# A change to a kernel

A Trainium2 kernel in Tile for eight cores. Each change is traced through the code before it is run; then its result is given, and at the end why.

## The reference

~~~python
import jax, jax.numpy as jnp
from jax import lax
import numpy as np
D_MODEL = 1024
BATCH = 1
SEQ = 512
DEPTH = 2
N_MIXERS = 2
N_A = (DEPTH + 1) // 2
N_B = DEPTH // 2
HG_EXPAND = 128
HG_HEADS = D_MODEL // 128
HG_FDIM = HG_HEADS * HG_EXPAND
HG_VDIM = D_MODEL // HG_HEADS
HG_CHUNK = 64
FOX_HEAD_DIM = 64
FOX_HEADS = D_MODEL // FOX_HEAD_DIM
FOX_BLOCK = 128
D_FF = 4 * D_MODEL
N_MOD = 6
EPS = 1e-6
kernel_name = "hybrid_hgrn2_fox_adaln_block"
def rmsnorm(x, w):
    xf = x.astype(jnp.float32)
    y = xf * lax.rsqrt(jnp.mean(xf * xf, axis=-1, keepdims=True) + EPS)
    return (y * w.astype(jnp.float32)).astype(x.dtype)
def modulate(x, w, shift, scale):
    return rmsnorm(x, w) * (1 + scale[:, None, :]) + shift[:, None, :]
def hgrn2_mixer(h, w_in, w_out, lb, gn_w):
    B, S, _ = h.shape
    H, dk, dv, C = HG_HEADS, HG_EXPAND, HG_VDIM, HG_CHUNK
    N = S // C
    proj = h @ w_in
    q, fz, i, g = jnp.split(proj, [HG_FDIM, 2 * HG_FDIM, 2 * HG_FDIM + D_MODEL], axis=-1)
    q = jax.nn.silu(q.astype(jnp.float32))
    lbf = lb.astype(jnp.float32)
    logf = jnp.logaddexp(jnp.log(lbf), jnp.log1p(-lbf) + jax.nn.log_sigmoid(fz.astype(jnp.float32)))
    k = -jnp.expm1(logf)
    v = i.astype(jnp.float32)
    def to_chunks(t, d):
        return t.reshape(B, N, C, H, d).transpose(1, 0, 3, 2, 4)
    qc, kc, gc, vc = to_chunks(q, dk), to_chunks(k, dk), to_chunks(logf, dk), to_chunks(v, dv)
    causal = jnp.tril(jnp.ones((C, C), dtype=bool))
    def step(state, inp):
        qb, kb, gb, vb = inp
        G = jnp.cumsum(gb, axis=2)
        diff = G[:, :, :, None, :] - G[:, :, None, :, :]
        decay = jnp.exp(jnp.where(causal[:, :, None], diff, -jnp.inf))
        A = jnp.einsum('bhtk,bhsk,bhtsk->bhts', qb, kb, decay)
        o = jnp.einsum('bhts,bhsv->bhtv', A, vb) + jnp.einsum('bhtk,bhkv->bhtv', qb * jnp.exp(G), state)
        G_last = G[:, :, -1:, :]
        new_state = jnp.exp(G_last[:, :, 0, :])[..., None] * state + \
            jnp.einsum('bhsk,bhsv->bhkv', kb * jnp.exp(G_last - G), vb)
        return new_state, o
    state0 = jnp.zeros((B, H, dk, dv), jnp.float32)
    _, o = lax.scan(step, state0, (qc, kc, gc, vc))
    o = o.transpose(1, 0, 3, 2, 4).reshape(B, S, H, dv)
    o = rmsnorm(o, gn_w).reshape(B, S, D_MODEL)
    o = (o * jax.nn.silu(g.astype(jnp.float32))).astype(h.dtype)
    return o @ w_out
def fox_mixer(h, w_in, b_f, qn_w, kn_w, w_out):
    B, S, _ = h.shape
    H, dh, blk = FOX_HEADS, FOX_HEAD_DIM, FOX_BLOCK
    proj = h @ w_in
    q, k, v, g, fz = jnp.split(proj, [D_MODEL, 2 * D_MODEL, 3 * D_MODEL, 4 * D_MODEL], axis=-1)
    q = rmsnorm(q.reshape(B, S, H, dh), qn_w).transpose(0, 2, 1, 3)
    k = rmsnorm(k.reshape(B, S, H, dh), kn_w).transpose(0, 2, 1, 3)
    v = v.reshape(B, S, H, dh).transpose(0, 2, 1, 3)
    logf = jax.nn.log_sigmoid(fz.astype(jnp.float32) + b_f.astype(jnp.float32))
    F = jnp.cumsum(logf, axis=1).transpose(0, 2, 1)
    scale = 1.0 / np.sqrt(dh)
    kpos = jnp.arange(S)
    def block(bi):
        start = bi * blk
        qb = lax.dynamic_slice_in_dim(q, start, blk, axis=2)
        Fq = lax.dynamic_slice_in_dim(F, start, blk, axis=2)
        s = jnp.einsum('bhqd,bhkd->bhqk', qb, k).astype(jnp.float32) * scale
        s = s + (Fq[..., :, None] - F[..., None, :])
        qpos = start + jnp.arange(blk)
        s = jnp.where(kpos[None, :] <= qpos[:, None], s, -jnp.inf)
        p = jax.nn.softmax(s, axis=-1)
        return jnp.einsum('bhqk,bhkd->bhqd', p.astype(v.dtype), v)
    o = lax.map(block, jnp.arange(S // blk))
    o = o.transpose(1, 0, 3, 2, 4).reshape(B, S, D_MODEL)
    o = o * jax.nn.sigmoid(g)
    return o @ w_out
def sqrelu_mlp(h, w1, w2):
    a = jax.nn.relu(h @ w1)
    return (a * a) @ w2
def setup_float32(seed: int = 0) -> dict:
    key = jax.random.key(0)
    ks = jax.random.split(key, 20)
    D, F = D_MODEL, HG_FDIM
    nrm = jax.random.normal
    return {
        "x": nrm(ks[0], (BATCH, SEQ, D), jnp.float32),
        "c": nrm(ks[1], (BATCH, D), jnp.float32),
        "w_mod": nrm(ks[2], (DEPTH, D, N_MOD * D), jnp.float32) * (0.5 * D ** -0.5),
        "b_mod": nrm(ks[3], (DEPTH, N_MOD * D), jnp.float32) * 0.02,
        "norm1_w": 1.0 + 0.05 * nrm(ks[4], (DEPTH, D), jnp.float32),
        "norm2_w": 1.0 + 0.05 * nrm(ks[5], (DEPTH, D), jnp.float32),
        "hg_w_in": nrm(ks[6], (N_A, D, 2 * F + 2 * D), jnp.float32) * D ** -0.5,
        "hg_w_out": nrm(ks[7], (N_A, D, D), jnp.float32) * D ** -0.5,
        "hg_lb": 0.5 * nrm(ks[8], (DEPTH + 1, F), jnp.float32),
        "hg_gn_w": 1.0 + 0.05 * nrm(ks[9], (N_A, HG_VDIM), jnp.float32),
        "fox_w_in": nrm(ks[10], (N_B, D, 4 * D + FOX_HEADS), jnp.float32) * D ** -0.5,
        "fox_b_f": jax.random.uniform(ks[11], (N_B, FOX_HEADS), jnp.float32, 1.0, 4.0),
        "fox_qn_w": 1.0 + 0.05 * nrm(ks[12], (N_B, FOX_HEAD_DIM), jnp.float32),
        "fox_kn_w": 1.0 + 0.05 * nrm(ks[13], (N_B, FOX_HEAD_DIM), jnp.float32),
        "fox_w_out": nrm(ks[14], (N_B, D, D), jnp.float32) * D ** -0.5,
        "mlp_w1": nrm(ks[15], (DEPTH, D, D_FF), jnp.float32) * D ** -0.5,
        "mlp_w2": nrm(ks[16], (DEPTH, D_FF, D), jnp.float32) * D_FF ** -0.5,
        "final_w": 1.0 + 0.05 * nrm(ks[17], (D,), jnp.float32),
    }
def reference_float32(x, c, w_mod, b_mod, norm1_w, norm2_w, hg_w_in, hg_w_out, hg_lb, hg_gn_w,
              fox_w_in, fox_b_f, fox_qn_w, fox_kn_w, fox_w_out, mlp_w1, mlp_w2, final_w):
    lb_all = jnp.cumsum(jax.nn.softmax(hg_lb.astype(jnp.float32), axis=0), axis=0)
    c_act = jax.nn.silu(c)
    for i in range(DEPTH):
        mod = c_act @ w_mod[i] + b_mod[i]
        sh1, sc1, g1, sh2, sc2, g2 = jnp.split(mod, N_MOD, axis=-1)
        h = modulate(x, norm1_w[i], sh1, sc1)
        j = i // N_MIXERS
        if i % N_MIXERS == 0:
            y = hgrn2_mixer(h, hg_w_in[j], hg_w_out[j], lb_all[i], hg_gn_w[j])
        else:
            y = fox_mixer(h, fox_w_in[j], fox_b_f[j], fox_qn_w[j], fox_kn_w[j], fox_w_out[j])
        x = x + g1[:, None, :] * y
        h = modulate(x, norm2_w[i], sh2, sc2)
        x = x + g2[:, None, :] * sqrelu_mlp(h, mlp_w1[i], mlp_w2[i])
    return rmsnorm(x, final_w)
_drawn_inputs = setup_float32
def setup_float32(seed=0):
    import zlib
    import numpy as np
    out = dict(_drawn_inputs(seed))
    spreads = {}
    factors = {'norm1_w': 3.949,
     'hg_lb': 8.0,
     'hg_gn_w': 4.854,
     'fox_qn_w': 21.494,
     'fox_kn_w': 8.0,
     'norm2_w': 4.5}
    for name, (base, spread) in spreads.items():
        noise = np.random.default_rng([zlib.crc32(name.encode()), seed]).standard_normal(out[name].shape)
        drawn = base * np.exp(spread * noise) if base else spread * noise
        out[name] = __import__('jax').numpy.asarray(drawn.astype(out[name].dtype))
    for name, factor in factors.items():
        out[name] = (out[name] * factor).astype(out[name].dtype)
    return out
def setup_inputs():
    return {k: jnp.asarray(v).astype(jnp.bfloat16) for k, v in setup_float32(0).items()}
def reference(**inputs):
    out = reference_float32(**{k: v.astype(jnp.float32) for k, v in inputs.items()})
    return jax.tree.map(lambda v: v.astype(jnp.bfloat16), out)
~~~

## The kernel

This version passes the check below. Parts that the changes do not touch are left out, as marked.

~~~python
import numpy as np
import concourse.bass as bass
from concourse import mybir
AF = mybir.ActivationFunctionType
ALU = mybir.AluOpType
AX = mybir.AxisListType
BF = mybir.dt.bfloat16
F32 = mybir.dt.float32
G = [list(range(8))]
R8 = ("core_a", "core_b", "hbm")
EPS = 1e-6
D, S = 1024, 512
NH = 2
N = S // NH
NB = N // 128
# ... lines 16 to 56 left out
def _body(tc, nc, ins, outs, cp, wk, pp):
    import ml_dtypes
    C = _consts()
    V, SC, PE, PL = nc.vector, nc.scalar, nc.tensor, nc.gpsimd
    ctr = [0]
    def nm(p):
        ctr[0] += 1
        return f"{p}_{ctr[0]}"
    def sb(shape, dt=F32, name="t"):
        return cp.tile(shape, dt, name=nm(name))
    def wt(shape, dt=F32, tag="t", bufs=2):
        return wk.tile(shape, dt, name=nm(tag), tag=tag, bufs=bufs)
# ... lines 69 to 74 left out
    def psa():
# ... lines 76 to 78 left out
    def pso():
        return ps("o", 2)
    def warm(n, alloc=psf):
        p = alloc()
        for _ in range(n):
            PE.matmul(p[:], lhsT=onesb[:, 0:128], rhs=onesb[:], start=True, stop=True)
    early = np.concatenate([C["eye"], C["masks"]], 1).astype(ml_dtypes.bfloat16)
    late = np.concatenate([C["causal"], C["bd"], C["sel"], C["tri"]], 1).astype(ml_dtypes.bfloat16)
# ... lines 87 to 91 left out
    def gate(ap):
# ... lines 93 to 102 left out
    wmod = [sb([128, 6144], BF, "wmod") for _ in range(2)]
# ... lines 104 to 125 left out
    nf = sb([128, S], BF, "nf")
    AT = sb([128, 4, 128], BF, "AT")
    PL.memset(AT[:], 0.0)
    hbrow, mbrow0, mbrow1, fbrow = (sb([128, n], BF, "brow") for n in (512, 512, 512, 514))
    PL.memset(hbrow[:], 0.0)
    splts = [sb([128, NB, 128], BF, "spl") for _ in range(NH)]
    th = sb([128, 1], F32, "cth")
    SC.activation(th[:], c_col[:], AF.Tanh, scale=0.5)
    ch = sb([128, 1], F32, "ch")
    V.tensor_scalar(ch[:], th[:], 0.5, 0.5, op0=ALU.mult, op1=ALU.add)
    cact = sb([128, 1], BF, "cact")
    V.tensor_mul(cact[:], ch[:], c_col[:])
    p = pso()
# ... lines 139 to 149 left out
    def open_exchanges(which, tiles, views=()):
        if "cm" in coll:
            coll["cm"].__exit__(None, None, None)
        if which is None:
            return
        coll["dst"] = {k: t[:] for k, t in tiles.items()}
        n = len(tiles)
        if views:
            for k, f in views.items():
                coll["dst"][k] = f(tiles)
        coll["cm"] = tc.collective(replica_groups=G, shared_outs=[t[:] for t in tiles.values()], sems=len(coll["dst"]), stream="x")
        coll["cc"] = coll["cm"].__enter__()
        coll["sem"] = dict(zip(coll["dst"], coll["cc"].sems))
    def send(key, src, a2a=False):
        cc, dst, sem = coll["cc"], coll["dst"][key], coll["sem"][key]
        if a2a:
            inc = cc.remote_dma_broadcast_einops(dst, src, remote_sem=sem, rearrange="R p S f -> S p R f")
        else:
            inc = cc.remote_dma_broadcast_einops(dst, src, remote_sem=sem, repeat="R p f -> S p R f")
        cc.wait_inc(sem, inc, acquire=[dst])
        return dst
    def big(tag):
        return wt([128, 8, N], BF, tag, 4)
    def small():
        return wt([128, 8, NB], F32, "sse", 12)
    open_exchanges("start", {
        "xT": xT, "xss": sb([128, 8, 4], F32, "xsse"), "mod0a": sb([128, 8, 16], F32, "mevery"),
        "mod0b": sb([128, 8, 32], F32, "mevery"), "o0": big("exA"), "o1": big("exA"), "x0": big("exA"), "x1": big("exA"),
        "t0": small(), "t1": small(), "mod1": sb([128, 8, 48], F32, "mevery")})
    send("xT", xb[:])
# ... lines 180 to 184 left out
    xsse = send("xss", xss[:])
    mod = [sb([128, 48], F32, "mod") for _ in range(2)]
    pmod_tile = [None]
    def mod_mm(l, a, b, p=None):
        o_ = a
        if p is None:
# ... lines 191 to 201 left out
    def mod_recv(l, a, b, every):
        msum = sb([128, b - a], F32, "msum")
        V.tensor_reduce(msum[:], every.rearrange("p r f -> p f r"), axis=AX.X, op=ALU.add)
        V.tensor_add(mod[l][:, a:b], msum[:], bmod[l][:, a:b])
    mev = send("mod0a", mod_out(mod_mm(0, 0, 16)))
# ... lines 207 to 210 left out
    gate(hw[0:1, 0, 128:129])
    load_hw(1)
    gate(hw[0:1, 0, 384:385])
    load_hw(3)
    gate(hw[0:1, 0, 256:257])
# ... lines 216 to 227 left out
    w2 = [sb([128, 4, 1024], BF, "w2") for _ in range(2)]
# ... lines 229 to 233 left out
    fo = sb([128, 8, 128], BF, "fo")
    ld(cst2[:], late_d[:, :])
    ld(bfbc[:], ins["fox_b_f"][0:1, :].to_broadcast([128, 2]))
    ld(fo[:], ins["fox_w_out"][0].rearrange("(k p) c -> p k c", p=128))
# ... lines 238 to 249 left out
    V.tensor_reduce(lbm[:], lcol[:], axis=AX.X, op=ALU.max, negate=True)
    lbe = sb([128, 3], F32, "lbe")
    lbs = sb([128, 1], F32, "lbs")
    SC.activation(lbe[:], lcol[:], AF.Exp, bias=lbm[:], accum_out=lbs[:])
# ... lines 254 to 258 left out
    V.tensor_scalar(oml[:], lb[:], -1.0, 1.0, op0=ALU.mult, op1=ALU.add)
    fb = sb([128, 1], F32, "fb")
    V.tensor_scalar(fb[:], oml[:], 0.5, None, op0=ALU.mult)
# ... lines 262 to 264 left out
    V.tensor_scalar(ka[:], oml[:], 0.25, None, op0=ALU.mult)
    kb = sb([128, 1], F32, "kb")
    V.tensor_scalar(kb[:], oml[:], -0.25, None, op0=ALU.mult)
    warm(7, pso)
    def own(dst, src, k):
        tmp = sb([128, k, 8], F32, "owntmp")
        V.tensor_mul(tmp[:], src.rearrange("p (m k) -> p m k", k=8), oneh[:].unsqueeze(1).to_broadcast([128, k, 8]))
        V.tensor_reduce(dst, tmp[:], axis=AX.X, op=ALU.add)
# ... lines 273 to 281 left out
    def stats_0(sse, nb=NB):
        ss = wt([128, nb], F32, f"ss{nb}")
        V.tensor_reduce(ss[:], sse.rearrange("p r b -> p b r"), axis=AX.X, op=ALU.add)
        var = wt([128, nb], F32, f"var{nb}")
        V.tensor_scalar(var[:], ss[:], 1.0 / D, EPS, op0=ALU.mult, op1=ALU.add)
# ... lines 287 to 296 left out
    def stats_act(sse, nb=NB, split=True):
        ss = wt([128, nb], F32, f"ss{nb}")
        V.tensor_reduce(ss[:], sse.rearrange("p r b -> p b r"), axis=AX.X, op=ALU.add)
        lv = wt([128, nb], F32, f"var{nb}")
        SC.activation(lv[:], ss[:], AF.Ln, bias=epscol[:], scale=1.0 / D)
        r = wt([128, nb], F32, f"rs{nb}")
        SC.activation(r[:], lv[:], AF.Exp, scale=-0.5)
        sd = wt([128, nb], BF, f"sd{nb}")
        SC.activation(sd[:], lv[:], AF.Exp, scale=0.5)
        return r, sd, split_cols(r[:], nb) if split else None
    def stats_b(a, nb=NB, alloc=pss, act=True, rb=True):
        r, sd, hl = a
        p = alloc() if nb == 2 else pso()
        p2 = p[:, 256:512] if nb == 2 else pso()[:]
# ... lines 311 to 314 left out
        std_row = wt([128, nb * 128], BF, f"std_row{nb}", 1 if nb == 4 else 2)
        if act:
            V.tensor_copy(std_row[:], p[:, 0:nb * 128])
# ... lines 318 to 320 left out
        return dict(r=r[:], std_row=std_row, r_bc=r_bc, p=p, p2=p2)
# ... lines 322 to 331 left out
    for k in range(8):
        if k % 4 == 3:
            SC.activation(xT[:, k, :], xT[:, k, :], AF.Copy, scale=A1[:, k:k + 1])
        else:
            V.tensor_scalar(xT[:, k, :], xT[:, k, :], A1[:, k:k + 1], None, op0=ALU.mult)
# ... lines 337 to 339 left out
    def bias_cols(sh, w, chunks, ncol, rows=True, alloc=pss):
        p = alloc()
# ... lines 342 to 345 left out
        if not rows:
            bf = sb([128, 4], F32, "bcolf")
            if alloc is not pss:
# ... lines 349 to 351 left out
        bc = sb([128, 5], BF, "bcol")
        lo, hi = chunks[0], min(chunks[-1] + 1, 4)
        V.tensor_copy(bc[:, lo:hi], p[:, lo:hi])
        if chunks[-1] == 4:
            V.tensor_copy(bc[0:ncol - 512, 4:5], p[0:ncol - 512, 4:5])
        return bc
    def bias_rows(bc, r, chunks, ncol, act=False):
        p = pss()
        for m in chunks:
            if m < 4:
                PE.matmul(p[:, m * 128:(m + 1) * 128], lhsT=bc[:, m:m + 1].to_broadcast([128, 128]), rhs=identb, start=True, stop=True)
# ... lines 363 to 367 left out
        if chunks[-1] == 4:
            mw = ncol - 512
            p = psf()
            PE.matmul(p[0:1, 0:mw], lhsT=bc[0:mw, 4:5], rhs=identb[0:mw, 0:mw], start=True, stop=True)
            SC.activation(r[0:1, 512:ncol], p[0:1, 0:mw], AF.Copy)
    def mm8(p, w, c0, cn, xa):
        for k in range(8):
            PE.matmul(p, lhsT=w[:, k, c0:c0 + cn], rhs=xa[:, k, :], start=(k == 0), stop=False)
    def r1(p, c0, cn, brow, std_row):
        PE.matmul(p, lhsT=brow[:, c0:c0 + cn], rhs=std_row[:], start=False, stop=True)
    def mm8_tok(p, w, c0, cn, xa, b):
        for k in range(8):
            PE.matmul(p, lhsT=xa[:, k, b * 128:(b + 1) * 128], rhs=w[:, k, c0:c0 + cn], start=(k == 0), stop=False)
    def r1_tok(p, c0, cn, brow, std_row, b):
        PE.matmul(p, lhsT=std_row[:, b * 128:(b + 1) * 128], rhs=brow[:, c0:c0 + cn], start=False, stop=True)
    xa = xT
    pf = psb()
    def pfk(*ks):
        for k in ks:
            PE.matmul(pf[:], lhsT=hw[:, k, 0:128], rhs=xa[:, k, :], start=(k == 0), stop=False)
# ... lines 388 to 391 left out
    r_bc, std_row, r = st["r_bc"], st["std_row"], st["r"]
    bias_rows(bc0, hbrow, [0, 1], 512)
    pq = psb()
    def pqk(*ks):
        for k in ks:
            PE.matmul(pq[:], lhsT=hw[:, k, 128:256], rhs=xa[:, k, :], start=(k == 0), stop=False)
    pqk(0, 1, 2, 3)
    r1(pf[:], 0, 128, hbrow, std_row)
    zf = sb([128, S], F32, "zf4")
    for h in range(NH):
        sl = slice(h * N, (h + 1) * N)
        V.tensor_mul(zf[:, sl], pf[:, sl], r_bc[:, sl])
        SC.activation(zf[:, sl], zf[:, sl], AF.Tanh, scale=0.5)
# ... lines 405 to 407 left out
    r1(pq[:], 128, 128, hbrow, std_row)
    T = sb([128, S], F32, "T4")
    V.tensor_scalar(T[:], zf[:], fb[:], fa[:], op0=ALU.mult, op1=ALU.add)
    KLs = [wt([128, S], BF, "KL4", 8)]
    SC.activation(KLs[0][:], zf[:], AF.Identity, bias=ka[:], scale=kb[:])
# ... lines 413 to 436 left out
    SC.activation(tq[:], zq[:], AF.Tanh, scale=0.5)
# ... lines 438 to 441 left out
    for i in range(2):
        pv = psa()
        for b in range(2 * i, 2 * i + 2):
            mm8_tok(pv[:, (b % 2) * 128:(b % 2 + 1) * 128], hw, 384, 128, xa, b)
            r1_tok(pv[:, (b % 2) * 128:(b % 2 + 1) * 128], 384, 128, hbrow, std_row, b)
        pvs.append(pv)
    QR = wt([128, S], BF, "QR4", 3)
    V.scalar_tensor_tensor(QR[:], tq[:], 1.0, zq[:], op0=ALU.add, op1=ALU.mult)
    q2 = wt([128, S], BF, "QR4", 3)
    V.tensor_mul(q2[:], QR[:], T[:])
    pa = [psb() for _ in range(2)]
    pmod = mod_mm(0, 16, 48)
    pcol = pmod_tile[0][:, 64:75]
    PE.matmul(pcol, lhsT=rows2[:], rhs=identb[0:11, 0:11], start=True, stop=True)
# ... lines 456 to 462 left out
    p67 = pso()
    pg = psf()
    def pgk(k):
        PE.matmul(pg[:], lhsT=hw[:, k, 256:384], rhs=xa[:, k, :], start=(k == 0), stop=False)
# ... lines 467 to 485 left out
    PL.tensor_scalar(q3[:], bl(QR, 3), tot[:, 2:3], None, op0=ALU.mult)
    k0 = sb([128, 128], BF, "k0")
    PL.tensor_scalar(k0[:], bl(KL, 0), tot[:, 1:2], None, op0=ALU.mult)
    px = pso()
    for i in range(2):
        PE.matmul(bl(px, i), lhsT=bl(KL, 2 * i), rhs=bl(QR, 2 * i + 1), start=True, stop=True)
# ... lines 492 to 497 left out
    def put_v(b):
        SC.activation(v[:, b, :], pvs[b // 2][:, (b % 2) * 128:(b % 2 + 1) * 128], AF.Copy, scale=r[:, b:b + 1])
# ... lines 500 to 506 left out
    zg = sb([128, S], BF, "zg4")
# ... lines 508 to 512 left out
    def fine_sum(i):
        with nc.allow_low_precision(reason="one level is nonzero per entry"):
            V.tensor_reduce(a32[:, 2 * i:2 * i + 2, :], am[:, 2 * i:2 * i + 2, :, :].rearrange("p b l t -> p b t l"), axis=AX.X, op=ALU.add)
# ... lines 516 to 519 left out
    def gate_z(h):
        V.tensor_mul(half(zg, h), half(pg, h), half(r_bc, h))
        SC.activation(half(tg, h), half(zg, h), AF.Tanh, scale=0.5)
    po = [None] * NH
    o = [None] * NH
    def out_blocks(h):
        po[h] = pso()
        for b in range(2):
# ... lines 528 to 533 left out
            for i, (l_, r_) in enumerate(mm):
# ... lines 535 to 538 left out
    def out_stat(sq):
# ... lines 540 to 543 left out
        V.tensor_scalar(ms[:], pm[:, 0:NB], 1.0 / 128.0, EPS, op0=ALU.mult, op1=ALU.add)
# ... lines 545 to 547 left out
    def out_bc(rso):
        hl = split_cols(rso[:], NB)
        pb = psa()
        bcast_cols(pb, hl, NB)
        return pb
    def out_send(h, pb):
        gg = wt([128, N], F32, "gg")
        V.scalar_tensor_tensor(gg[:], pb[:, 0:N], gnh[:], half(gatet, h), op0=ALU.mult, op1=ALU.mult)
        o2 = wt([128, N], BF, "o2")
        V.tensor_mul(o2[:], po[h][:, 0:N], gg[:])
        o[h] = send(f"o{h}", o2[:])
    def gate_t(h):
        V.scalar_tensor_tensor(half(gatet, h), half(tg, h), 1.0, half(zg, h), op0=ALU.add, op1=ALU.mult)
# ... lines 561 to 565 left out
    ph = psa()
    for i, kk in enumerate((k0[:], bl(KL, 1))):
        for j, qq in enumerate((bl(QR, 2), q3[:])):
# ... lines 569 to 578 left out
    r1(pg[:], 256, 128, hbrow, std_row)
    mev = send("mod0b", mine0)
# ... lines 581 to 590 left out
    V.tensor_scalar(gnh[:], cols2[:, 8:9], 0.5, None, op0=ALU.mult)
# ... lines 592 to 600 left out
    modo = [sb([128, 6], F32, "modo") for _ in range(2)]
    Aown = {}
    def make_A(l, i, w):
        t = sb([128, 1], F32, "Aown")
        V.tensor_scalar(t[:], modo[l][:, 3 * i + 1:3 * i + 2], 1.0, None, op0=ALU.add)
        V.tensor_mul(t[:], t[:], w)
        Aown[l, i] = t
    own(modo[0][:], mod[0][:], 6)
    make_A(0, 1, own_nw[:, 2:3])
    kncol = cols2[:, 10:11]
    fw = wt([128, 8, 514], BF, "xf", 1)
# ... lines 612 to 615 left out
    def load_fw(i):
        sec = (0, 1, 3, 2)[i]
        gate(fw[0:1, 0, i * 128:i * 128 + 1])
        ld(fw[:, :, i * 128:(i + 1) * 128], fwd[:, :, bass.ds(pid_sp * 128 + sec * 1024, 128)])
# ... lines 620 to 623 left out
    xres = {h: xown[:, h * N:(h + 1) * N] for h in range(NH)}
    xe, sse, gr2s, recvs, r2s = {}, {}, {}, {}, {}
    def sumsq(x, h, alloc=pss):
        nb = 1 if h in ("q0", "q1") else NB
        if alloc is not pss:
# ... lines 629 to 632 left out
        p = alloc()
        for b in range(nb):
            PE.matmul(p[:, b:b + 1], lhsT=sq[:, b * 128:(b + 1) * 128], rhs=onesb[:, 0:1], start=True, stop=True)
        ssp = wt([128, nb], F32, f"ssp{nb}")
        V.tensor_copy(ssp[:], p[:, 0:nb])
        sse[h] = send(f"t{h}", ssp[:])
    def send_x(h, A, alloc=pss, act=False):
        x = xres[h]
        xa = wt([128, N], BF, "xa")
        if act:
            SC.activation(xa[:], x, AF.Copy, scale=A)
        else:
            V.tensor_scalar(xa[:], x, A, None, op0=ALU.mult)
        xe[h] = send(f"x{h}", xa[:])
        if act:
            yield
        yield from sumsq(x, h, alloc)
    def send_final(h):
        x = xa = xres[h]
        n = 128 if h in ("q0", "q1") else N
        yield
        p = pso()
        for b in range(n // 128):
            PE.matmul(p[:, b * 128:(b + 1) * 128], lhsT=xa[:, b * 128:(b + 1) * 128], rhs=diagfw, start=True, stop=True)
        xt = wt([128, n], BF, "xt" if n == N else "xtq")
        V.tensor_copy(xt[:], p[:, 0:n])
        xe[h] = send(f"x{h}", xt[:])
# ... lines 660 to 666 stand in the diff
        yield
        xn = wt([128, N], F32, "xn", 2)
        V.scalar_tensor_tensor(xn[:], p[:, 0:N], g, xres[h], op0=ALU.mult, op1=ALU.add)
        xres[h] = xn[:]
        yield from send_x(h, A, act=act)
    def mlpsum(h, A, alloc=pss):
        p = pso()
        n = 128 if h in ("q0", "q1") else N
        for k in range(8):
            PE.matmul(p[:, 0:n], lhsT=identb, rhs=recvs[h][:, k, :], start=(k == 0), stop=(k == 7))
        if alloc is not pss:
            yield
        y = wt([128, n], F32, "tf")
        V.tensor_mul(y[:], p[:, 0:n], gr2s[h])
        if alloc is not pss:
            yield
        xn = wt([128, n], F32, "xn2", 2) if A is not None else wt([128, n], BF, "xa" if n == N else "xaq")
        V.tensor_add(xn[:], y[:], xres[h])
        xres[h] = xn[:]
        if alloc is not pss:
            yield
        yield from (send_final(h) if A is None else send_x(h, A, alloc))
    def x_tokens(h):
        xb = wt([128, N], BF, "varrow")
        PL.tensor_copy(xb[:], xres[h])
        yield
        p = pso()
# ... lines 694 to 698 left out
    def tok_sum(q, h):
        xT, r2, k_ = r2s["x"], r2s[h][:, q:q + 1], f"q{q}"
        pA, pB = pso(), psa()
# ... lines 702 to 705 left out
        V.scalar_tensor_tensor(xs, pB[:, 0:128], r2, xT[:, q, 1, :], op0=ALU.mult, op1=ALU.add)
        sq = wt([128, N], BF, "sq")[:, 0:128]
        ssp = wt([128, 1], F32, "ssp1")
        SC.activation(sq, xs, AF.Square, accum_out=ssp[:])
        sse[k_] = send(f"t{k_}", ssp[:])
        xt = wt([128, 128], BF, "xtq")
        V.scalar_tensor_tensor(xt[:], pA[:, 0:128], r2, xT[:, q, 0, :], op0=ALU.mult, op1=ALU.add)
        xe[k_] = send(f"x{k_}", xt[:])
    bcol0 = [None]
    def mlp(h, l, brow, g, alloc, early, quarters=False, banks=None):
        xa = xe[h]
        a2 = wt([128, 4, N], BF, "a2")
        pl = [alloc() for _ in range(2)] if banks is None else {}
        st, zt = {}, {}
        def z(m):
# ... lines 721 to 723 left out
            V.scalar_tensor_tensor(t, st["std_row"][:], (brow or bcol0[0])[:, m:m + 1], pl[m][:, 0:N], op0=ALU.mult, op1=ALU.add)
            V.scalar_tensor_tensor(a2[:, m, :], t, 0.0, t, op0=ALU.max, op1=ALU.mult)
        def zpair():
            zt[0] = wt([128, 512], BF, "ar")
            for m in range(2):
                V.scalar_tensor_tensor(zt[0][:, m * N:(m + 1) * N], st["std_row"][:], (brow or bcol0[0])[:, m:m + 1], pl[m][:, 0:N], op0=ALU.mult, op1=ALU.add)
            for m in range(2):
                t = zt[0][:, m * N:(m + 1) * N]
                V.scalar_tensor_tensor(a2[:, m, :], t, 0.0, t, op0=ALU.max, op1=ALU.mult)
        def up(m, ks=range(8)):
            if banks is not None:
                if ks[0] == 0:
                    pl[m] = banks[m]()
                for k in ks:
                    PE.matmul(pl[m][:, 0:N], lhsT=w1[l][:, k, m * 128:(m + 1) * 128], rhs=xa[:, k, :], start=(k == 0), stop=(k == 7))
                return
            for k in ks:
                PE.matmul(pl[m // 2][:, (m % 2) * N:(m % 2 + 1) * N], lhsT=w1[l][:, k, m * 128:(m + 1) * 128], rhs=xa[:, k, :], start=(k == 0 and m % 2 == 0), stop=False)
        def act(i):
            for j in range(2):
                m = 2 * i + j
                PE.matmul(pl[i][:, j * N:(j + 1) * N], lhsT=brow[:, m * 128:(m + 1) * 128], rhs=st["std_row"][:], start=False, stop=(j == 1))
# ... lines 746 to 761 left out
        if early is True:
            st.update(stats_b(sta))
        up(1, range(4))
        if early == "mid":
            r2s[h] = wt([128, NB], F32, "r2q", 1)
            PL.tensor_tensor(r2s[h][:], sta[0][:], sta[0][:], op=ALU.mult)
# ... lines 768 to 771 left out
        if banks is not None:
# ... lines 773 to 795 left out
        def make_gr2():
            V.scalar_tensor_tensor(gr2[:], st["r_bc"][:], g, st["r_bc"][:], op0=ALU.mult, op1=ALU.mult)
        part = wt([128, 8, N], BF, "part", 1)
        if quarters:
# ... lines 800 to 808 left out
            pA, pB, pB2, pC = alloc(), psf(), psb(), psb()
# ... lines 810 to 822 left out
            recvs["q0"] = send("aq0", pq_[0], True)
# ... lines 824 to 827 left out
            pD, pE = alloc(), alloc()
# ... lines 829 to 832 left out
            recvs["q1"] = send("aq1", pq_[1], True)
# ... lines 834 to 838 left out
                    PE.matmul(p[:, j * N:(j + 1) * N], lhsT=w2[l][:, k, m * 128:(m + 1) * 128], rhs=a2[:, k, :], start=(k == 0 and j == 0), stop=(k == 3 and j == 1))
        for i in range(4):
            p = alloc() if i != 1 else None
            if i == 0:
                down(p, i, (0, 1))
                p1 = psf()
                down(p1, 1, (0, 1))
                yield "d0"
                down(p, i, (2, 3))
            elif i == 1:
                p = p1
                down(p, i, (2, 3))
            else:
                down(p, i, range(4))
            dst = part[:, 2 * i:2 * i + 2, :]
            if i % 2 == 0:
                V.tensor_copy(dst, p[:])
                if i == 0:
                    make_gr2()
            else:
                SC.activation(dst, p[:], AF.Copy)
            if i < 3:
                yield f"d{i}"
        recvs[h] = send(f"a{h}", part[:], True)
    kT = [sb([128, S], BF, "kT") for _ in range(2)]
# ... lines 864 to 869 stand in the diff
        def v(s, b):
            if b == 0:
                s.pv = psb()
            for k in range(8):
                PE.matmul(s.pv[:, b * 130:b * 130 + 130], lhsT=s.xa[:, k, b * 128:(b + 1) * 128], rhs=fw[:, k, 384:514], start=(b == 0 and k == 0), stop=False)
        def st0(s):
            s.st = stats_0(sse[s.h])
        def k(s, a=0, b=8):
            if a == 0:
                s.pk = [psf() if s.h else psb(), None]
            for k in range(a, b):
                PE.matmul(s.pk[0][:, 0:N], lhsT=fw[:, k, 128:256], rhs=s.xa[:, k, :], start=(k == 0), stop=False)
        def st1(s):
            s.st = stats_1(s.st)
        def st1a(s):
            var, r, nb = s.st
            s.sd = wt([128, nb], BF, f"sd{nb}")
            V.tensor_mul(s.sd[:], var[:], r[:])
        def st1b(s):
            var, r, nb = s.st
            s.hl = wt([128, 2, nb], BF, f"hl{nb}")
            V.tensor_copy(s.hl[:, 0, :], r[:])
        def st1c(s):
            var, r, nb = s.st
            V.tensor_sub(s.hl[:, 1, :], r[:], s.hl[:, 0, :])
            s.st = (r, s.sd, s.hl)
        def st2(s, part=None):
            if part in (None, 0):
                st = stats_b(s.st, alloc=pso if s.h else pss, act=part is None)
                s.r_bc, s.std_row, s.r, s.sp_, s.p2 = st["r_bc"], st["std_row"], st["r"], st["p"], st["p2"]
            if part == 1:
                V.tensor_copy(s.std_row[:], s.sp_[:, 0:N])
            if part == 2:
                SC.activation(s.r_bc[:], s.p2[:, 0:N], AF.Copy)
        def zp(s):
            for b in range(NB):
                PE.matmul(s.pv[:, b * 130:b * 130 + 130], lhsT=s.std_row[:, b * 128:(b + 1) * 128], rhs=s.brow[:, 384:514], start=False, stop=(b == NB - 1))
# ... lines 907 to 912 left out
        def var(s):
            s.varrow = wt([128, N], BF, "varrow")
            V.tensor_mul(s.varrow[:], s.std_row[:], s.std_row[:])
        def zv(s, b):
            if 1:
                V.scalar_tensor_tensor(s.zz[:, b, :], s.pv[:, b * 130 + 128:b * 130 + 130], s.r[:, b:b + 1], bfbc[:], op0=ALU.mult, op1=ALU.add)
        def za(s, i=None):
            if i != 1:
                s.az = wt([128, NB, 2], F32, "az")
                V.scalar_tensor_tensor(s.az[:], s.zz[:], -1.0, s.zz[:], op0=ALU.mult, op1=ALU.max)
            if i != 0:
                V.tensor_scalar(s.zz[:], s.zz[:], 0.0, None, op0=ALU.min)
        def q(s, a=0, b=8):
            if a == 0:
                s.pk[1] = psb() if s.h else psa()
            for k in range(a, b):
                PE.matmul(s.pk[1][:, 0:N], lhsT=fw[:, k, 0:128], rhs=s.xa[:, k, :], start=(k == 0), stop=False)
        def kb(s, i=0):
            PE.matmul(s.pk[i][:, 0:N], lhsT=s.brow[:, 128 - 128 * i:256 - 128 * i], rhs=s.std_row[:], start=False, stop=True)
# ... lines 932 to 935 left out
        def ls(s, i):
            if i == 0:
                SC.activation(s.az[:], s.az[:], AF.Exp, scale=-1.0)
            else:
                SC.activation(s.az[:], s.az[:], AF.Ln, bias=1.0)
        def vf(s):
            for b in range(NB):
                SC.activation(vF[:, s.h * NB + b, :].rearrange("p (h c) -> p h c", h=2)[:, :, 0:64], s.pv[:, b * 130:b * 130 + 128].rearrange("p (h c) -> p h c", h=2), AF.Copy, scale=s.r[:, b:b + 1])
        def F1(s):
            src = wt([128, 4, 2], F32, "fsrc")
            if s.h == 0:
                V.memset(src[:, 2, :], 0.0)
            else:
                V.tensor_add(src[:, 2, :], nl[:, 0, :], nl[:, 1, :])
            V.tensor_sub(src[:, 0:2, :], s.az[:], s.zz[:])
            if s.h == 0:
                V.tensor_copy(src[:, 3, :], src[:, 0, :])
                V.tensor_copy(nl[:, 0:2, :], src[:, 0:2, :])
            else:
                V.tensor_add(src[:, 3, :], src[:, 2, :], src[:, 0, :])
            s.src = src[:].rearrange("p a b -> p (a b)")
        def F2(s):
            s.pF = pss()
            PE.matmul(s.pF[:, 0:4], lhsT=trif[:], rhs=s.src[:, 0:4], start=True, stop=False)
            PE.matmul(s.pF[:, 0:4], lhsT=onecol[:].to_broadcast([128, 128]), rhs=s.src[:, 4:8], start=False, stop=True)
        def g(s, a, b):
# ... lines 962 to 970 stand in the diff
            PE.matmul(s.pk[i][:, N:2 * N], lhsT=epsmat[:], rhs=s.varrow[:], start=False, stop=True)
        def ms(s, i, j=None):
            if i == 0 and j != 1:
                s.mst = wt([128, 512], F32, "ms", 1)
            sl = slice(i * N, (i + 1) * N)
            if j != 1:
                SC.activation(s.mst[:, sl], s.pk[i][:, N:2 * N], AF.Ln)
            if j != 0:
                SC.activation(s.mst[:, sl], s.mst[:, sl], AF.Exp, scale=-0.5)
        def Fc(s):
            s.fc = wt([128, NB, 2], F32, "Fc")
            V.tensor_copy(s.fc[:], s.pF[:, 0:2 * NB].rearrange("p (b h) -> p b h", h=2))
            s.splt = splts[s.h]
            V.tensor_copy(s.splt[:, :, 0:2], s.pF[:, 0:2 * NB].rearrange("p (b h) -> p b h", h=2))
        def sp(s):
            hi, mid, lo = (s.splt[:, :, 2 * i:2 * i + 2] for i in range(3))
            res = wt([128, NB, 2], F32, "fsrc2")
            PL.tensor_sub(res[:], s.fc[:], hi)
            PL.tensor_sub(mid, s.fc[:], hi)
            PL.tensor_sub(lo, res[:], mid)
        def kn(s, i):
            sl = slice(64 * i, 64 * i + 64)
            V.scalar_tensor_tensor(kT[i][sl, s.t0:s.t0 + N], s.pk[0][sl, 0:N], kncol[sl, :], s.mst[sl, 0:N], op0=ALU.mult, op1=ALU.mult)
        def qn(s):
            qns[s.h] = wt([128, N], BF, "qn")
            V.scalar_tensor_tensor(qns[s.h][:], s.pk[1][:, 0:N], qncol[:], s.mst[:, N:2 * N], op0=ALU.mult, op1=ALU.mult)
        def nf(s):
            pF = pss()
            for b in range(NB):
                PE.matmul(pF[:, b * 128:(b + 1) * 128], lhsT=s.splt[:, b, :], rhs=identb, start=True, stop=True)
            SC.activation(nf[:, s.t0:s.t0 + N], pF[:, 0:N], AF.Copy)
        def sg0(s):
# ... lines 1003 to 1009 stand in the diff
            e.tensor_scalar(s.zg[:], s.zg[:], 1e15, 1.0, op0=ALU.min, op1=ALU.add)
        def sg2(s, i):
            if i == 0:
                SC.activation(s.zg[:], s.zg[:], AF.Ln)
            else:
                s.gate = wt([128, N], BF, "gate")
# ... lines 1016 to 1021 stand in the diff
            s.tiles = [[(b, 0), (b, 1)] for b in range(NB)] if h == 0 else [[(b, hd)] for b in range(NB) for hd in range(2)]
            s.S, s.X = {}, {}
            s.po = None
        def dims(s, i):
            b = s.tiles[i][0][0]
            qb = s.h * NB + b
            return len(s.tiles[i]), b, qb, (qb + 1) * 128
        def score(s, i, alloc):
            n, b, qb, L = s.dims(i)
            p = alloc()
            for j, (_, hd) in enumerate(s.tiles[i]):
                pj = p[:, j * L:(j + 1) * L]
                PE.matmul(pj, lhsT=s.qn[:, b * 128:(b + 1) * 128], rhs=kT[hd][:, 0:L], start=True, stop=False)
                PE.matmul(pj, lhsT=selb[:, hd, :], rhs=nf[:, 0:L], start=False, stop=False)
                PE.matmul(p[:, j * L + L - 128:(j + 1) * L], lhsT=identb, rhs=causb, start=False, stop=True)
            s.S[i] = p
        def mx(s, i):
            n, b, qb, L = s.dims(i)
            p = s.S[i]
            nmx = wt([128, 2], F32, "nmx", 4)
            V.tensor_reduce(nmx[:, 0:n], p[:, 0:n * L].rearrange("p (j l) -> p j l", j=n), axis=AX.X, op=ALU.max, negate=True)
            s.S[i] = (p, nmx)
        def ex(s, i):
            n, b, qb, L = s.dims(i)
# ... lines 1046 to 1048 left out
            for j in range(n):
                SC.activation(pr[:, j * L:(j + 1) * L], p[:, j * L:(j + 1) * L], AF.Exp, bias=nmx[:, j:j + 1], accum_out=ls[:, j:j + 1])
            s.S[i] = (pr, ls)
        def rcp(s, i):
            n, b, qb, L = s.dims(i)
# ... lines 1054 to 1057 left out
        def norm(s, i, rcp=True):
            if rcp:
                s.rcp(i)
            n, b, qb, L = s.dims(i)
            pr, rl = s.S[i]
            dgs = []
            for j in range(n):
                dg = wt([128, 128], BF, "dg", 4)
                V.tensor_scalar(dg[:], identb, rl[:, j:j + 1], None, op0=ALU.mult)
                dgs.append(dg)
            s.S[i] = (pr, dgs)
        def probs(s, i):
            n, b, qb, L = s.dims(i)
            pr, dgs = s.S[i]
            pt = psa()
            for j in range(n):
                for kb_ in range(qb + 1):
                    c0 = j * L + kb_ * 128
                    PE.matmul(pt[:, c0:c0 + 128], lhsT=pr[:, c0:c0 + 128], rhs=dgs[j][:], start=True, stop=True)
            s.S[i] = pt
        def pt(s, i, e=None):
            n, b, qb, L = s.dims(i)
            pT = wt([128, S], BF, "pT", 3)
            if e is V:
                V.tensor_copy(pT[:, 0:n * L], s.S[i][:, 0:n * L])
            else:
                SC.activation(pT[:, 0:n * L], s.S[i][:, 0:n * L], AF.Copy)
            s.X[i] = pT
        def outp(s, i):
            n, b, qb, L = s.dims(i)
            if s.po is None:
                s.po = pso()
            for j, (_, hd) in enumerate(s.tiles[i]):
                for kb_ in range(qb + 1):
                    c0 = j * L + kb_ * 128
# ... lines 1093 to 1098 stand in the diff
            o[s.h] = send(f"o{s.h}", og[:])
    def final(h):
        nb = 1 if h in ("q0", "q1") else NB
        ss = wt([128, nb], F32, f"ss2{nb}")
        V.tensor_reduce(ss[:], sse[h].rearrange("p r b -> p b r"), axis=AX.X, op=ALU.add)
        r = wt([128, nb], F32, f"fr{nb}")
        SC.activation(r[:], ss[:], AF.Ln, bias=epscol[:], scale=1.0 / D)
        SC.activation(r[:], r[:], AF.Exp, scale=-0.5)
        yield
        ev = xe[h].rearrange("p r (b f) -> p b r f", b=nb)
        for b in range(nb):
            if b:
                yield
            ot = ots[:, 2 + int(h[1]) if nb == 1 else b]
            if h == "q1":
                V.tensor_scalar(ot[:, 0:7, :], ev[:, b, 0:7, :], r[:, b:b + 1], None, op0=ALU.mult)
                SC.activation(ot[:, 7:8, :], ev[:, b, 7:8, :], AF.Copy, scale=r[:, b:b + 1])
            else:
# ... lines 1117 to 1122 stand in the diff
                return False
        return True
    def run(g):
        while step(g):
            pass
    op = [outproj(h, ho, modo[0][:, 2:3], Aown[0, 1][:], pso, h == 1) for h in range(NH)]
    A4 = [0, 1, 2, 3]
    A5 = [0, 1, 2, 3, 4]
    warm(3, psa)
    step(op[0], 2)
    step(op[1])
    run(op[0])
    step(op[1])
    mev1 = send("mod1", mod_out(pmod1[:, 0:48]))
    make_sh(0, 1)
    step(op[1])
    warm(3)
    m0 = mlp(0, 0, None, modo[0][:, 5:6], psb, False, False, (pso, pso, psf, psb))
    qncol = sb([128, 1], F32, "qncol")
    V.tensor_scalar(qncol[:], cols2[:, 9:10], 0.125, None, op0=ALU.mult)
    trif = sb([128, 128], F32, "trif")
    V.tensor_copy(trif[:], cst2[:, 512:640])
    onecol = sb([128, 1], F32, "onecol")
    V.memset(onecol[:], 1.0)
    own_fw = sb([128, 1], F32, "own_fw")
    own(own_fw[:], cols2[:, 0:8], 1)
    V.tensor_scalar(diagfw, identb, own_fw[:], None, op0=ALU.mult)
# ... lines 1150 to 1154 left out
    gate(fw[0:1, 0, 512:513])
    ld(fw[:, :, 512:514], fwd[:, :, bass.ds(pid_sp * 2 + 4096, 2)])
    load_fw(1)
    load_fw(2)
    load_fw(3)
    gate(w1[1][0:1, 0, 0:1])
    ld(w1[1][:], ins["mlp_w1"][1].rearrange("(k p) c -> p k c", p=128))
    open_exchanges("B", {"a0": big("exB"), "x0": big("exB"), "a1": big("exB"), "x1": big("exB"), "t0": small(), "t1": small()})
    mod_recv(1, 0, 48, mev1)
    step(m0)
    own(modo[1][:], mod[1][:], 6)
    step(m0, 3)
    PL.tensor_copy(dcat[:, 1, :], identb)
    for hd in range(2):
        PL.memset(kT[hd][64 - 64 * hd:128 - 64 * hd, :], 0.0)
    PL.memset(vF[:], 0.0)
    m1 = mlp(1, 0, None, modo[0][:, 5:6], psa, True, False, (psa, psa, psb, pso))
    step(m1, 2)
    step(m0, 3)
    run(m0)
    step(m1)
    make_A(1, 0, own_nw[:, 1:2])
    make_A(1, 1, own_nw[:, 3:4])
    make_sh(1, 0)
    make_sh(1, 1)
    gate(w2[1][0:1, 0, 0:1])
    ld(w2[1][:], ins["mlp_w2"][1].rearrange("(k p) c -> p k c", p=128))
    step(m1)
# ... lines 1183 to 1188 stand in the diff
    step(m1, 2)
    run(s0)
    run(m1)
    SC.preload_act_table_set("natural_log_exp_and_others")
    s1 = mlpsum(1, Aown[1, 0][:], psa)
    f0 = fox_proj(0, fbrow)
    f0.v(0)
    f0.st0()
    f0.v(1)
    f0.k()
    f0.st1()
    f0.st2()
    f0.var()
    f0.g(0, 3)
    step(s1)
    f0.kb(0)
    f0.sq(0)
    f0.zp()
    f0.q(0, 4)
    f0.pm(0)
    f0.q(4, 8)
    f0.kb(1)
    step(s1)
    f0.zv(0)
# ... lines 1213 to 1225 left out
    f0.F2()
    f0.pm(1)
    f0.vf()
    f0.ms(1)
    f0.kn(0)
    f0.Fc()
    f0.sp()
    V.tensor_copy(bcol1[:], pbias[:, 0:4])
    run(s1)
    f0.kn(1)
    f0.g(3, 8)
    f0.qn()
    f0.sg0()
    f1 = fox_proj(1, fbrow)
    f0.nf()
    f1.v(0)
    f0.sge()
    a0 = fox_attn(0)
    a0.score(0, psa)
    f1.k(0, 3)
    f1.st0()
    a0.mx(0)
    a0.ex(0)
    a0.score(1, psa)
# ... lines 1250 to 1256 stand in the diff
    f1.st2(0)
    f1.v(1)
# ... lines 1259 to 1266 stand in the diff
    a0.norm(1)
    f1.var()
# ... lines 1269 to 1279 stand in the diff
    f1.ms(0, 1)
# ... lines 1281 to 1289 stand in the diff
    f1.sq(1)
    f1.F2()
    f1.pm(1)
    f1.ms(1)
    f1.kn(0)
    f1.Fc()
    f1.sp()
# ... lines 1297 to 1321 stand in the diff
    a1.probs(0)
    a1.pt(0)
    a1.mx(2)
    run(op[0])
    a1.ex(2)
    a1.norm(1)
    a1.mx(3)
    a1.ex(3)
    m0 = mlp(0, 1, bcol1, modo[1][:, 5:6], psb, False, False, (psb, psb, psf, psa))
    step(m0)
    a1.probs(1)
    a1.pt(1)
    a1.outp(0)
    a1.norm(2)
    a1.norm(3)
    step(m0)
    a1.probs(2)
    a1.pt(2)
    step(m0)
    a1.outp(1)
    a1.probs(3)
# ... lines 1343 to 1355 stand in the diff
    step(op[1], 2)
    step(m0, 3)
    run(op[1])
    run(m0)
    m1 = mlp(1, 1, bcol1, modo[1][:, 5:6], psa, "mid", True, (psa, psa, psb, psb))
    xtok = x_tokens(1)
    step(xtok)
    step(m1, 4)
    run(xtok)
    step(m1)
    s0 = mlpsum(0, None)
    step(s0)
    step(m1, 2)
    step(m1)
    step(s0)
    step(m1)
    run(s0)
    ots = wt([128, 4, 8, 128], BF, "xf", 1)
    f0 = final(0)
    step(m1, 2)
    step(f0)
    step(m1)
    step(f0)
    run(m1)
    run(f0)
# ... lines 1381 to 1387 left out
    open_exchanges(None, None)
~~~

## The check

Each version is built for the chip and then run in the instruction-level simulator with its race detector on. The run must end, and the outputs must be finite and agree with the reference within bounds. A version can fail by a data race, a semaphore race, a deadlock, NaN or inf, wrong values, a read of memory that it has not written, or a refusal by the build. The simulator fills memory that was never written with NaN and refuses most reads of bytes that still belong to an earlier tile. Tile gives a tile its slot at its first write; tiles of one tag take their slots in the order in which the code first writes them, while other ready work may be reordered; a deadlock over slots is found when the kernel is built.

## Change 1, to the kernel above

~~~diff
--- before.py
+++ after.py
@@ -660,7 +660,10 @@
         yield from sumsq(x, h)
     def outproj(h, w, g, A, alloc=pso, split=False, act=False):
         p = alloc()
-        for k in range(8):
+        for q in oq if o[h] is None else ():
+            for k in range(8):
+                PE.matmul(p[:, q * 128:(q + 1) * 128], lhsT=w[:, k, :], rhs=oq[q][:, k, :], start=(q == 0 and k == 0), stop=(q == 1 and k == 7))
+        for k in range(8) if o[h] is not None else ():
             if split and k == 4:
                 yield
             PE.matmul(p[:, 0:N], lhsT=w[:, k, :], rhs=o[h][:, k, :], start=(k == 0), stop=(k == 7))
@@ -864,6 +867,7 @@
     vF = sb([128, S // 128, 384], BF, "vF")
     nl = sb([128, 4, 2], F32, "nl")
     qns = [None] * NH
+    nbg = sb([128, 1], F32, "nbg")
     class fox_proj:
         def __init__(s, h, brow):
             s.h, s.brow, s.xa, s.t0 = h, brow, xe[h], h * N
@@ -962,9 +966,7 @@
             if a == 0:
                 s.pg = pso()
             for k in range(a, b):
-                PE.matmul(s.pg[:, 0:N], lhsT=fw[:, k, 256:384], rhs=s.xa[:, k, :], start=(k == 0), stop=False)
-            if b == 8:
-                r1(s.pg[:, 0:N], 256, 128, s.brow, s.std_row)
+                PE.matmul(s.pg[:, 0:N], lhsT=fw[:, k, 256:384], rhs=s.xa[:, k, :], start=(k == 0), stop=(k == 7))
         def pm(s, i):
             sl = slice(i * N, (i + 1) * N)
             PE.matmul(s.pk[i][:, N:2 * N], lhsT=bdb, rhs=s.sqt[:, sl], start=True, stop=False)
@@ -1003,7 +1005,7 @@
             s.zg = wt([128, N], F32, "zf")
             V.tensor_mul(s.zg[:], s.pg[:, 0:N], s.r_bc[:])
         def sge(s):
-            SC.activation(s.zg[:], s.zg[:], AF.Exp, scale=-1.0)
+            SC.activation(s.zg[:], s.zg[:], AF.Exp, bias=nbg[:], scale=-1.0)
         def sg1(s, e=PL):
             if e is PL:
                 s.sge()
@@ -1016,6 +1018,7 @@
                 SC.activation(s.gate[:], s.zg[:], AF.Exp, scale=-1.0)
         def sg1p(s):
             PL.tensor_scalar(s.zg[:], s.zg[:], 1e15, 1.0, op0=ALU.min, op1=ALU.add)
+    oq = {}
     class fox_attn:
         def __init__(s, h):
             s.h, s.qn, s.first = h, qns[h], True
@@ -1093,6 +1096,18 @@
                     PE.matmul(s.po[:, b * 128:(b + 1) * 128], lhsT=vF[:, kb_, 128 * hd:128 * hd + 128], rhs=s.X[i][:, c0:c0 + 128],
                               start=s.first, stop=(i == len(s.tiles) - 1 and j == n - 1 and kb_ == qb))
                     s.first = False
+        def outq(s, i, alloc):
+            n, b, qb, L = s.dims(i)
+            s.pob = alloc()
+            for j, (_, hd) in enumerate(s.tiles[i]):
+                for kb_ in range(qb + 1):
+                    c0 = j * L + kb_ * 128
+                    PE.matmul(s.pob[:, 0:128], lhsT=vF[:, kb_, 128 * hd:128 * hd + 128], rhs=s.X[i][:, c0:c0 + 128],
+                              start=(j == 0 and kb_ == 0), stop=(j == n - 1 and kb_ == qb))
+        def ogq(s, i):
+            og = wt([128, 128], BF, "o2q")
+            V.tensor_mul(og[:], s.pob[:, 0:128], s.gate[:, i * 128:(i + 1) * 128])
+            oq[i] = send(f"o0q{i}", og[:])
         def og(s):
             og = wt([128, N], BF, "o2")
             V.tensor_mul(og[:], s.po[:, 0:N], s.gate[:])
@@ -1117,6 +1132,8 @@
                 V.tensor_scalar(ot[:], ev[:, b, :, :], r[:, b:b + 1], None, op0=ALU.mult)
             t0 = (N + 128 * int(h[1]) if nb == 1 else h * N) + b * 128
             nc.sync.dma_start(out=outs[0][0, t0:t0 + 128, :], in_=ot.rearrange("p r f -> p (r f)"))
+    def quarter(key, q):
+        return lambda tiles: tiles[key][:].rearrange("p r f -> p (r f)").rearrange("p (q r f) -> p q r f", q=2, r=8)[:, q]
     def step(g, n=1):
         for _ in range(n):
             if next(g, 0) == 0:
@@ -1183,6 +1200,7 @@
     bc = bias_cols(shb[1, 0], fw, A5, 514)
     step(m1)
     bias_rows(bc, fbrow, A5, 514, True)
+    V.tensor_scalar(nbg[:], bc[:, 2:3], -1.0, None, op0=ALU.mult)
     step(m1)
     s0 = mlpsum(0, Aown[1, 0][:])
     step(s0)
@@ -1250,7 +1268,9 @@
     f1.st1a()
     f1.st1b()
     f1.st1c()
-    open_exchanges("C", {"o0": big("exA"), "o1": big("exA"), "x0": big("exA"), "x1": big("exA"), "t0": small(), "t1": small()})
+    open_exchanges("C", {"o0": big("exA"), "o1": big("exA"), "x0": big("exA"), "x1": big("exA"), "t0": small(), "t1": small()},
+                   {f"o0q{q}": quarter("o0", q) for q in range(2)})
+    o[0] = None
     a0.mx(1)
     a0.ex(1)
     f1.k(3, 8)
@@ -1259,8 +1279,10 @@
     a0.norm(0)
     f0.sg1(V)
     a0.probs(0)
+    f0.sg2(0)
     a0.pt(0)
-    f0.sg2(0)
+    f0.sg2(1)
+    a0.gate = f0.gate
     f1.st2(1)
     f1.kb(0)
     f1.sq(0)
@@ -1269,11 +1291,11 @@
     f1.zp()
     f1.zv(0)
     f1.zv(1)
+    a0.outq(0, pso)
+    a0.ogq(0)
     f1.za()
     a0.probs(1)
     a0.pt(1)
-    f0.sg2(1)
-    a0.gate = f0.gate
     f1.pm(0)
     f1.ms(0, 0)
     f1.ls(0)
@@ -1281,9 +1303,8 @@
     f1.ls(1)
     f1.st2(2)
     f1.q(0, 3)
-    a0.outp(0)
-    a0.outp(1)
-    a0.og()
+    a0.outq(1, psa)
+    a0.ogq(1)
     f1.F1()
     f1.q(3, 8)
     f1.kb(1)
@@ -1297,25 +1318,24 @@
     for i in range(2):
         PL.tensor_scalar(gcat[:, i, :], dcat[:, i, :], modo[1][:, 5:6], None, op0=ALU.mult)
     f1.kn(1)
-    f1.g(0, 8)
+    op = [outproj(h, fo, modo[1][:, 2:3], Aown[1, 1][:], pso) for h in range(NH)]
+    step(op[0])
+    f1.nf()
+    f1.g(0, 4)
     f1.qn()
-    f1.sg0()
-    f1.nf()
-    f1.vf()
-    f1.sge()
-    op = [outproj(h, fo, modo[1][:, 2:3], Aown[1, 1][:], pso, act=(h == 0)) for h in range(NH)]
     a1 = fox_attn(1)
     step(op[0])
+    f1.vf()
     a1.score(0, psa)
-    step(op[0])
-    f1.sg1p()
     a1.mx(0)
     a1.ex(0)
     a1.score(1, psa)
     a1.mx(1)
+    f1.g(4, 8)
+    f1.sg0()
     a1.ex(1)
-    step(op[0])
-    f1.sg2(0)
+    f1.sge()
+    f1.sg1p()
     a1.score(2, psf)
     a1.score(3, psb)
     a1.norm(0)
@@ -1343,13 +1363,12 @@
     a1.pt(3, V)
     step(m0)
     a1.outp(2)
+    f1.sg2(0)
     f1.sg2(1)
     a1.gate = f1.gate
     a1.outp(3)
     a1.og()
     step(m0, 2)
-    def quarter(key, q):
-        return lambda tiles: tiles[key][:].rearrange("p r f -> p (r f)").rearrange("p (q r f) -> p q r f", q=2, r=8)[:, q]
     open_exchanges("D", {"a0": big("exB"), "a1": big("exB"), "x0": big("exB"), "x1": big("exB"), "t0": small(), "t1": small()},
                    {f"{a}q{q}": quarter(f"{a}1", q) for a in "axt" for q in range(2)})
     step(m0)
~~~

### Trace

1. The hunks, in order.
- `outproj`: a branch for `o[h] is None` accumulates from `oq[q]` into `p[:, q*128:(q+1)*128]`.
- `nbg`: a new [128,1] F32 tile.
- `g`: drops the bias matmul `r1`; `stop=(k == 7)` closes the group.
- `sge`: gains `bias=nbg[:]`.
- `oq = {}`, `outq`, `ogq`: per-quarter output of token half 0, new tag `"o2q"`, keys `o0q0`, `o0q1`.
- `quarter` moves up.
- `nbg` is written from `bc[:, 2:3]`.
- Exchange C gets two views of `o0`; `o[0] = None`.
- `f0.sg2`, `a0.gate`, `outq`/`ogq`, `op`, `f1.nf`, `f1.g`, `f1.vf`, `f1.sg0`, `f1.sge`, `f1.sg1p` and `f1.sg2` are reordered; `act` is dropped.

2. Does the `outproj` branch read the right bytes? In layer 0, `o[h]` comes from `out_send`, so the conditional gives `()` for the first loop and `oq` is not evaluated. In layer 1, `o[0] = None` precedes the creation of the generators, and the first `step(op[0])` comes after `a0.ogq(0)` and `a0.ogq(1)`, so `oq` holds keys 0 and 1 in order. For h=1 the generator is first stepped after `a1.og()`, which has rebound `o[1]`. Both branches are chosen when the body runs, not at construction.

3. PSUM bits of that accumulation: q=0,k=0 has start on columns 0:128 of a fresh bank, which clears the written-bits of the whole bank. q=0,k=1..7 accumulate. q=1,k=0 has no start on columns 128:256: bits are clear there, so it overwrites, and k=1..7 add. The Trainium skill's PSUM page allows exactly this, first flag only on the first matmul, with disjoint columns. The group ends at q=1,k=7. `p[:, 0:N]` with N=256 is then fully written.

4. Views. `o0` is `big("exA")`, [128, 8, 256], 2048 columns flattened, split q=2, r=8, f=128. `quarter("o0", q)` is [128, 8, 128], columns q*1024 to q*1024+1023. `ogq` sends `og` [128,128] with "R p f -> S p R f", the shape in which exchange D's `xq0` gets `xt` [128,128]. The reader takes `oq[q][:, k, :]`, [128,128], the contribution of rank k, matching `w[:, k, :]`. The two views are disjoint, each has its own semaphore (`sems=len(coll["dst"])` is 6+2=8, below D's 12), and each `wait_inc` acquires its own view. Key `o0` itself is never sent in C, nor is `a1` in D, so no wait hangs on it. `quarter` is defined before its first call. Two increments cannot satisfy one wait here.

5. The gate bias. Formerly pg held W·x plus brow·std, and times `r_bc` gave W·x·r + b. Now zg = W·x·r and Exp has scale -1 and bias -b, so the value is exp(-(zg+b)). Is column 2 the gate? `load_fw` puts section 3 (g) at i=2, columns 256:384, and `bias_rows` reads `bc[:, m]` for columns m*128. Chunk 2 covers 256:384. In zg the features are on partitions, so a [128,1] bias is the correct orientation. `bc[:, 0:4]` is written by the `V.tensor_copy` inside `bias_cols` with lo=0, hi=4, before `nbg`. The F32 bias is read in `f0.sge` well after. The min with 1e15 still follows in `sg1` and `sg1p`. Rounding of `bc` to bf16 already took place for `fbrow`.

6. `g` trips. f0: `g(0, 3)` starts at k=0, `g(3, 8)` stops at k=7; f1: `g(0, 4)`, then `g(4, 8)`; `sg0` reads after both. Each owns its `pso` bank, so no foreign start clears its bits between the halves.

7. `outq` by hand. i=0: n=2, b=0, qb=0, L=128; j=0 has start, c0=0; j=1 has stop, c0=128. i=1: qb=1, L=256; (j,kb)=(0,0) start, c0=0; (0,1) c0=128; (1,0) c0=256; (1,1) c0=384, stop. `vF` columns 0:128 hold v0 and zeros, 128:256 hold zeros and v1, since the write goes to (h c) with c=192 and [0:64], after a memset of 0. The result is both heads on 128 partitions. `gate[:, i*128:...]` is the same token block. `s.X[i]` is set by `pt(i)` before each call, and `a0.gate` is set before `ogq(0)`. VectorE multiplies one PSUM input with one SBUF input, which is legal.

8. Could slots deadlock? Tag "o" has 2. First writes: `f0.pg` (O1), `s1`'s p (O2), `f1.st2(0)` (O3), `a0.outq(0)` (O4), `op[0]` (O5), `f1.pg` (O6), `a1.po` (O7), `op[1]` (O8). O3 needs O2, read in the second `step(s1)`. O4 needs O1, read by `f0.sg0`. O5 needs O4, released by `ogq(0)`. O6 needs O3, finished by `st2(2)`. O7 needs O5, released by xn in the second step. O8 needs O6, released by `f1.sg0`. None of these releases depends on the later tile.

9. Tiles from `psa`: a0.score 0 and 1, probs 0, probs 1, then `outq(1, psa)`, then a1.score 0 and 1. The bank count is in lines left out; with two, `outq(1)` needs probs(0), released by `pt(0)`, and a1.score(1) needs `outq(1)`, released by `ogq(1)`. Even with more, only dataflow backwards in time is needed. `pss`: F2's tile ends at `Fc`, then `nf`, then `op[0]`'s sumsq. `f1.vf` still reads `pv` before a1.score(3, psb) needs its slot.

10. Moved reads. `f1.nf` precedes a1.score, `f1.vf` precedes a1.outp, `f1.qn` precedes `a1 = fox_attn(1)`, and `f1.sg2(0)` and `(1)` precede `a1.og`. `f1.sg1p` comes after `sge`. `f1.vf` writes blocks 2 and 3 of `vF`, a0 reads 0 and 1. `xe[0]` and `sse[0]` are complete after `run(op[0])`, before `m0` runs. PE waits at `step(op[0])` for remote quarters whose sends depend only on earlier work on each core, and every core runs the same order.

11. Growth: `"o2q"` is 2 × 256 bytes per partition plus a 4-byte `nbg`; small, and the total cannot be formed from the printed lines.

12. Weighing: no fault emerged. The riskiest new access is PE reading `oq[0]` and `oq[1]` inside one remotely written tile. It is closed by a separate semaphore and acquire per disjoint view in `send`. The forecast is a correct run.

Verdict before the run: it passes the check (chance of passing: 88 in 100).

### Result

The version passed the check.

## Why change 1 passed

A near version gave wrong values:

~~~text
AssertionError: relative error 4.758104e-02 > 2e-2
assert 0.04758103807943271 < 0.02
~~~

From that version to this one:

~~~diff
--- before.py
+++ after.py
@@ -1319,7 +1319,7 @@
         PL.tensor_scalar(gcat[:, i, :], dcat[:, i, :], modo[1][:, 5:6], None, op0=ALU.mult)
     f1.kn(1)
-    f1.nf()
     op = [outproj(h, fo, modo[1][:, 2:3], Aown[1, 1][:], pso) for h in range(NH)]
     step(op[0])
+    f1.nf()
     f1.g(0, 4)
     f1.qn()
@@ -1364,4 +1364,5 @@
     step(m0)
     a1.outp(2)
+    f1.sg2(0)
     f1.sg2(1)
     a1.gate = f1.gate
~~~

The easiest break is the gate chain of the second half, which the change cuts up and spreads out. `f1.sg0`, `f1.sge` and `f1.sg1p` leave 1 + min(exp(-(zg+b)), 1e15) in `s.zg`. `sg2` then has two parts: i=0 does `SC.activation(s.zg[:], s.zg[:], AF.Ln)`, i=1 does `SC.activation(s.gate[:], s.zg[:], AF.Exp, scale=-1.0)`. Only with both is the gate exp(-ln(1+exp(-z))) = sigmoid(z). The change deletes `f1.sg2(0)` from its old place after `step(op[0])`; the added `f1.sg2(0)` directly before `f1.sg2(1)` keeps the result right.

The near version has no such line, so its gate for h=1 is exp(-(1+exp(-z))): at z=0 about 0.135 instead of 0.5. Every value is finite, written and ordered, so only the comparison objects: "relative error 4.758104e-02 > 2e-2". The other differing line, `f1.nf()`, only changes place: it stands before `a1.score(0, psa)` in both versions, and its input `s.splt` is written earlier by `f1.Fc()` (columns 0:2) and `f1.sp()` (the mid and lo parts), so it cannot explain the values.

The rule comes from the code: each `sg2(i)` does a different one of the sigmoid's last two stages, and no dependency or detector demands the missing one.

On a chip. No chip run of this version is shown, and a pass in the simulator leaves that open.

The trace in hindsight. The forecast was right. Step 10 decided it: it lists "`f1.sg2(0)` and `(1)` precede `a1.og`" and "`f1.sg1p` comes after `sge`", the whole chain, though without saying what the Ln part does. Step 12 put the riskiest access at the `oq` views; the near run's fault lay in the gate instead. Recounted and holding: the 6+2=8 and 12 destinations, the quarter columns, the `outq` offsets 0, 128, 256, 384, and the eight first writes of tag "o" as far as the printed lines show them (where `pbias` is allocated is left out). Step 9 rests on bank counts in left-out lines, step 11 on an unformed total; the pass settles both for this version in the build and simulator.

To carry over. When a change splits or moves the calls of a staged in-place computation, such as `sge`, `sg1p`, `sg2(0)`, `sg2(1)`, count the stages per half and check that each still runs once and in order before the result is used. A missing stage can leave finite values that only the comparison catches.
